# A change to a kernel

A Trainium2 kernel in raw Bass. Each change is traced through the code before it is run; then its result is given, and at the end why.

## The inputs

From the reference program:

~~~python
D_MODEL = 1024
BATCH = 1
SEQ = 256
DEPTH = 2
CHUNK = 64
Q_BLOCK = 128
SSD_HEADS = 16
SSD_HEAD_DIM = 64
SSD_INNER = SSD_HEADS * SSD_HEAD_DIM
SSD_GROUPS = 2
SSD_STATE = 128
SSD_CONV = 4
SSD_CONV_DIM = SSD_INNER + 2 * SSD_GROUPS * SSD_STATE
SB_HEADS = 8
SB_HEAD_DIM = 64
SB_WIDTH = SB_HEADS * SB_HEAD_DIM
MLA_HEADS = 8
MLA_Q_RANK = 256
MLA_KV_RANK = 128
MLA_NOPE = 64
MLA_ROPE = 32
MLA_V = 64
ROPE_THETA = 10000.0
FOX_HEADS = 8
FOX_HEAD_DIM = 64
FOX_WIDTH = FOX_HEADS * FOX_HEAD_DIM
EVEN_IN = SSD_INNER + SSD_CONV_DIM + SSD_HEADS + 3 * SB_WIDTH
EVEN_OUT = SSD_INNER + SB_WIDTH
ODD_IN = MLA_Q_RANK + MLA_KV_RANK + MLA_ROPE + 3 * FOX_WIDTH + FOX_HEADS
ODD_OUT = MLA_HEADS * MLA_V + FOX_WIDTH
MOE_GROUPS = 4
MOE_EXPERTS_PER_GROUP = 4
MOE_EXPERTS = MOE_GROUPS * MOE_EXPERTS_PER_GROUP
MOE_TOP_K = 2
MOE_FF = 256
DEEPNORM_ALPHA = (2.0 * DEPTH) ** 0.25
DEEPNORM_BETA = (8.0 * DEPTH) ** -0.25
LN_EPS = 1e-5
RMS_EPS = 1e-6
N_EVEN = (DEPTH + 1) // 2
def setup_inputs(seed=0):
    out = dict(first_inputs(seed))
    for name, value in second_inputs(seed + 1).items():
        if name != "x":
            out[name + "_2"] = value
    return out
def setup_inputs(seed=0):
    import zlib
    import numpy as np
    out = dict(_drawn_inputs(seed))
    spreads = {}
    factors = {'ev_d_skip': 6.202,
     'ev_norm_g': 2.96,
     'od_q_norm_g': 8.0,
     'od_kv_norm_g': 8.0,
     'moe_b_group': 8.0,
     'moe_b_expert': 4.306,
     'l1_da_q_norm_2': 3.183,
     'l1_da_k_norm_2': 3.714,
     'l1_da_lambda_q1_2': 2.964,
     'l1_da_lambda_q2_2': 3.185,
     'l1_da_subln_2': 3.279,
     'l1_moe_norm_2': 3.969}
    for name, (base, spread) in spreads.items():
        noise = np.random.default_rng([zlib.crc32(name.encode()), seed]).standard_normal(out[name].shape)
        drawn = base * np.exp(spread * noise) if base else spread * noise
        out[name] = __import__('jax').numpy.asarray(drawn.astype(out[name].dtype))
    for name, factor in factors.items():
        out[name] = (out[name] * factor).astype(out[name].dtype)
    return out
~~~

## The kernel

This version passes the check below. Parts that the changes do not touch are left out, as marked.

~~~python
import math
import numpy as np
import concourse.bass as bass
from concourse import mybir
F32 = mybir.dt.float32
F32R = mybir.dt.float32r
I32 = mybir.dt.int32
ALU = mybir.AluOpType
ACT = mybir.ActivationFunctionType
AX = mybir.AxisListType.X
P = 128
D = 1024
S = 256
T = S // P
DC = D // P
# ... lines 16 to 21 left out
HD = 64
SB_W = SB_H * HD
Q_RANK, KV_RANK, NOPE, ROPE, V_DIM = 256, 128, 64, 32, 64
MLA_H = 8
MLA_K = NOPE + ROPE
# ... lines 27 to 34 left out
MOE_E, MOE_GRP = 16, 4
MOE2_E, MOE2_FF = 8, 3584
DENSE_FF = 2816
ALPHA = 4.0 ** 0.25
LN_EPS, RMS_EPS = 1e-5, 1e-6
LAMBDA_INIT = 0.8 - 0.6 * math.exp(-0.3)
NEG = -1.0e30
# ... lines 42 to 49 left out
def build(nc, w, out):
    sems = {}
    def sem(name):
        if name not in sems:
            sems[name] = nc.alloc_semaphore(name)
        return sems[name]
# ... lines 56 to 58 left out
    xT = sb("xT", [P, DC, S])
# ... lines 60 to 78 left out
    psum = [nc.alloc_psum_tensor(f"bank{i}", [P, 512], F32).ap() for i in range(8)]
    par = {}
    par_loads = []
    def param(name, shape, src, dt=F32):
        par[name] = sb("par_" + name, shape, dt)
# ... lines 84 to 162 left out
    FIRST_P, FIRST_O, PHASE, MIXER = {}, {}, {}, {}
    at_p = at_o = 0
    for k, (t, plan, outs) in enumerate((("ev", even_pieces, even_out), ("od", odd_pieces, odd_out),
                                         ("sg", sg_pieces, sg_out), ("da", da_pieces, da_out))):
# ... lines 167 to 169 left out
        PHASE[t] = k
    FIRST_U = {"mla": 0, "fox": MLA_H, "dat": MLA_H + FOX_H}
    ROUTER = {"m0": 0, "m1": 1, "m2": 2}
# ... lines 173 to 177 left out
    for t, plan, outs in (("ev", even_pieces, even_out), ("od", odd_pieces, odd_out), ("sg", sg_pieces, sg_out),
                          ("da", da_pieces, da_out)):
# ... lines 180 to 188 left out
    def vlink(ins, *also):
        counts["dve"] += 1
        ins.then_inc(sem("vector_step"), 1)
        nc.vector.wait_ge(sem("vector_step"), counts["dve"])
        for s in also:
            nc.vector.sem_inc(s, 1)
    V = nc.vector
    arena_used = []
    def minus_abs(dst, x):
        return V.scalar_tensor_tensor(out=dst, in0=x, scalar=-1.0, in1=x, op0=ALU.mult, op1=ALU.min)
# ... lines 199 to 233 left out
    sq, rstd = tiny(T), tiny(T)
# ... lines 235 to 275 left out
                last.then_inc(sem("xt_turned"), 1)
    def to_features_vector(t, gain=None):
        for b in range(DC // 2):
            V.wait_ge(sem("xt_turned"), DC // 2 * PHASE[t] + b + 1)
# ... lines 280 to 287 left out
        for n, (_, kind, g, cols) in enumerate(plan):
# ... lines 289 to 332 left out
    def out_vector(t, mixT, n_pieces, scale, gain=None):
        for g in range(2 * n_pieces):
# ... lines 335 to 342 left out
            ins.then_inc(sem("mixt_read"), 1)
        V.wait_ge(sem("out_piece"), FIRST_O[t] + n_pieces)
        for j in range(T):
            for half in range(2):
                hv = h[:, j, half * 512:(half + 1) * 512]
# ... lines 348 to 374 left out
    def attention_scalar(act, t, units, scale, masked, nbias, probs, sums, probsT):
        U0 = FIRST_U[t]
        for u in range(units + 1):
            if u < units:
# ... lines 379 to 381 left out
                for j, (a, b) in enumerate(((0, 1), (1, 3))):
                    ins = nc.scalar.activation(probs[:, u % 2, a:b, :], masked[:, u % 2, a:b, :], ACT.Exp,
                                               bias=nbias[:, u, j:j + 1], scale=scale, accum_out=sums[:, u, j:j + 1])
                ins.then_inc(sem("at_probs"), 1)
# ... lines 386 to 392 left out
    def attention_vector(t, units, scale, mask_of, masked, nbias, sums, write):
        U0 = FIRST_U[t]
        for u in range(units + 1):
            if u < units:
# ... lines 397 to 401 left out
                for j, (a, b) in enumerate(((0, 1), (1, 3))):
                    vlink(V.tensor_tensor_reduce(out=masked[:, u % 2, a:b, :], in0=z[:, a:b, :], in1=mask[:, a:b, :],
                                                 scale=1.0, scalar=-3.0e38, op0=ALU.add, op1=ALU.max,
                                                 accum_out=nbias[:, u, j:j + 1]))
                vlink(V.tensor_scalar(nbias[:, u, :], nbias[:, u, :], -scale, None, ALU.mult), sem("at_masked"))
# ... lines 407 to 411 left out
    def setup_gpsimd(pool):
        for ap, src in par_loads:
            pool.dma_start(ap, src, allow_slow_non_contiguous=True).then_inc(sem("params_landed"), 16)
# ... lines 415 to 422 left out
        def select(m, op, fill, cm, step, base=0):
# ... lines 424 to 429 left out
        for i in (0, 2):
            select(mask_causal[:, i, :], ALU.is_ge, NEG, 1, -1)
# ... lines 432 to 453 stand in the diff
    xp = xp_flat.rearrange("p (c t) -> p c t", c=CONV_C)
    xc = ca(CONV_C, S)
# ... lines 456 to 557 left out
    def even_scalar(act):
        A = nc.scalar
        n = 0
        for n, (name, _, _, _) in enumerate(even_pieces):
            full_wait(act, "ev", 0, n)
            b0 = psum[2 * (n % 3)]
            if name == "z":
                A.activation(zs[:, 0, n * 512:(n + 1) * 512], b0, ACT.Silu).then_inc(sem("bank0_read"), 1)
            elif name == "xbc":
                c = 4 * (n - 2)
                A.copy(xp[:, c:c + 2, 3:], b0.rearrange("p (c t) -> p c t", c=2)).then_inc(sem("bank0_read"), 1)
            elif name == "dt":
                A.copy(dt_raw[:, 0, :], b0[:, 0:SSD_H]).then_inc(sem("bank0_read"), 1)
# ... lines 571 to 573 left out
            elif name == "k":
                A.copy(sbk[:, 0:2, :], b0.rearrange("p (c t) -> p c t", c=2)).then_inc(sem("bank0_read"), 1)
            else:
                A.copy(sbv[:, 0, :], b0).then_inc(sem("bank0_read"), 1)
# ... lines 578 to 616 left out
    def even_vector(dve):
# ... lines 618 to 651 left out
        vlink(V.scalar_tensor_tensor(out=dt, in0=dt_raw, scalar=0.0, in1=dt_e, op0=ALU.max, op1=ALU.add))
        dve.wait_ge(sem("ev_a_exp"), 1)
        vlink(V.scalar_tensor_tensor(out=da, in0=dt, scalar=-1.0, in1=over(a_neg, 1, T), op0=ALU.mult, op1=ALU.mult),
              sem("ev_da_ready"))
# ... lines 656 to 688 left out
        for j in range(T):
            for half in range(2):
                heads = slice(8 * half, 8 * half + 8)
                cols = slice(512 * half, 512 * half + 512)
# ... lines 693 to 734 left out
        dve.sem_inc(sem("phase_done"), 1)
    carved = [0]
    def parts(name, *shape):
        at = carved[0]
        carved[0] += int(np.prod(shape))
        assert carved[0] <= ARENA
        return parts_at(name, arena_at + 4 * at, *shape)
    def plain(size):
        at = carved[0]
        carved[0] += size
        assert carved[0] <= ARENA
        return arena[:, at:at + size]
    GU_PIECES, DOWN_PIECES = DC // 2, BLK // P
# ... lines 748 to 754 stand in the diff
    junk_row = arena[:, carved[0]:carved[0] + D]
# ... lines 756 to 762 stand in the diff
    ov_x = pieces[:, 0, 0:DC * P].rearrange("p (c t) -> p c t", c=DC)
    ov_y = pieces[:, 0, DC * P:DC * P + D]
    ov_hidT = pieces[:, 1, 0:2 * P].rearrange("p (f t) -> p f t", f=2)
    gates = tiny(T, MOE_E)
    member = tiny(T, 8)
    row_of = tiny(T, 8)
    unit_row, unit_gate = tiny(T), tiny(T, 4)
    row_gate = tiny(4)
    SLOTS = P
# ... lines 772 to 784 stand in the diff
        b0, s0, _, _, nb = FFS[t]
# ... lines 786 to 795 stand in the diff
        def run(i):
            for c in range(1, period + 1):
                fn(make_step(t, u, i, c), make_step(t, u, i, c - 1), make_step(t, u, i, c + 1))
# ... lines 799 to 805 stand in the diff
        return last
    def units(eng, t, unit):
        n = FFS[t][3]
        with eng.Fori(0, n - 1) as u:
# ... lines 810 to 816 left out
    def gate_up_tensor(pe, st, x, pair):
        if pair == 0:
            pe.wait_ge(sem("hid_done"), st["s"] - 1 + CREDIT)
# ... lines 820 to 824 left out
    def turn_tensor(pe, st):
        pe.wait_ge(sem("hid_done"), st["s"] + 1 + CREDIT)
        for f in range(2):
            at = st["par"] * BLK + f * P
            last = nc.tensor.transpose(psum[2][:, at:at + P], hid[:, st["par"], f * P:(f + 1) * P], ident)
        last.then_inc(sem("hid_turned"), 1)
    def down_tensor(pe, st, final=False):
        pe.wait_ge(sem("hidt_split"), st["s"] + 1)
        for f in range(DOWN_PIECES):
            pe.wait_ge(sem("down_split"), DOWN_PIECES * st["G"] + f + 1 + DOWN_CREDIT)
            for half in range(2):
# ... lines 836 to 860 stand in the diff
        for j in range(T):
            nc.tensor.transpose(psum[7][:, j * P:(j + 1) * P], pick_t[:, j, :].bitcast(F32), ident)
        for j in range(T):
            last = nc.tensor.matmul(psum[7][:, 256:260], pick_t[:, j, :].bitcast(F32), unit_gate[:, j, :],
                                    start=(j == 0), stop=(j == T - 1))
# ... lines 866 to 878 stand in the diff
        pe.wait_ge(sem("phase_done"), phase)
# ... lines 880 to 886 stand in the diff
            n = route.shape[2]
            for j in range(T):
                for c in range(DC):
                    last = nc.tensor.matmul(psum[4][:, 32 * j:32 * j + n], xT[:, c, j * P:(j + 1) * P], route[:, c, :],
                                            start=(c == 0), stop=(c == DC - 1))
            last.then_inc(sem("route_logits"), 1)
            pe.wait_ge(sem("route_member"), ROUTER[t] + 1)
            before = keep_strict[:, 0, :]
            nc.tensor.matmul(psum[7][:, 0:8], before, member[:, 0, :], start=True, stop=True)
            nc.tensor.matmul(psum[7][:, 8:16], ones, member[:, 0, :], start=True, stop=False)
            nc.tensor.matmul(psum[7][:, 8:16], before, member[:, 1, :], start=False, stop=True)
# ... lines 898 to 908 stand in the diff
        def step(st, prev, following):
            gate_up_tensor(pe, st, x_of(st), 0)
            turn_tensor(pe, prev)
            gate_up_tensor(pe, st, x_of(st), 1)
            down_tensor(pe, prev, following is None)
# ... lines 914 to 920 stand in the diff
        ff_begin_tensor(pe, t, phase, route)
        q0 = FFS[t][2]
# ... lines 923 to 928 left out
            gate_up_tensor(pe, st, x, 1)
        def step(st, prev, following):
# ... lines 931 to 955 stand in the diff
    def gu_hi_scalar(act, blk, ks):
        for k in ks:
            if k == 0:
                act.wait_ge(sem(f"gu_landed{blk['slot']}"), 32 * blk["uses"])
# ... lines 960 to 962 left out
    def down_hi_scalar(act, blk, f):
        if f == 0:
            act.wait_ge(sem(f"down_landed{blk['slot']}"), 16 * blk["uses"])
        act.wait_ge(sem("down_piece"), DOWN_PIECES * (blk["s"] - 1) + f + 1 + DOWN_USED)
        nc.scalar.copy(dn_hi[:, f, :], ffw_d[:, blk["slot"], f, :]).then_inc(sem("down_hi_ready"), 1)
    def silu_scalar(act, st):
        act.wait_ge(sem("gu_piece"), GU_PIECES * (st["s"] + 1) + GU_USED)
        act.wait_ge(sem("hid_done"), st["s"] - 1 + CREDIT)
        nc.scalar.activation(silu_buf[:, st["par"], :], psum[st["par"]][:, 0:BLK], ACT.Silu).then_inc(sem("silu_done"), 1)
    def hidt_hi_scalar(act, st):
        act.wait_ge(sem("hid_turned"), st["s"] + 1)
        act.wait_ge(sem("down_piece"), DOWN_PIECES * (st["s"] - 1) + DOWN_USED)
        nc.scalar.copy(hidT_hi[:, st["par"]].rearrange("p f t -> p (f t)"),
                       psum[2][:, st["par"] * BLK:(st["par"] + 1) * BLK]).then_inc(sem("hidt_hi_ready"), 1)
    def rows_hi_scalar(act, q):
        for k in range(2):
            act.wait_ge(sem("gathered"), 2 * q + k + 1)
# ... lines 980 to 986 stand in the diff
    def ff_scalar(act, t):
        act.wait_ge(sem("phase_done"), PHASE[t])
        if t in ("ff", "m2"):
            rsqrt_scalar(act, sq, T)
# ... lines 991 to 1001 stand in the diff
            gu_hi_scalar(act, following, (3,))
            down_hi_scalar(act, st, 0)
            down_hi_scalar(act, st, 1)
        if t == "ff":
            def step(st, prev, following):
# ... lines 1007 to 1020 left out
            first = make_step(t, 0, 0, 0)
# ... lines 1022 to 1028 left out
        act.wait_ge(sem("route_masked"), ROUTER[t] + 1)
        nc.scalar.activation(r_e, r_e, ACT.Exp).then_inc(sem("route_exp"), 1)
        q0, nb = FFS[t][2], FFS[t][4]
        def unit(u, final):
            def step(st, prev, following):
# ... lines 1034 to 1039 left out
                silu_scalar(act, st)
                if nxt is not None:
                    gu_hi_scalar(act, nxt, (3,))
# ... lines 1043 to 1051 stand in the diff
        rows_hi_scalar(act, q0)
        begin(make_step(t, 0, 0, 0), make_step(t, 0, 0, 1))
        units(act, t, unit)
        overflow_scalar(act, t)
        if t in ("m0", "m1"):
# ... lines 1057 to 1069 stand in the diff
            rest(gu_lo[:, 2 * k:2 * k + 2, :], ffw_gu[:, blk["slot"], 2 * k:2 * k + 2, :], gu_hi[:, 2 * k:2 * k + 2, :])\
                .then_inc(sem("gu_split"), 1)
    def down_lo_vector(dve, blk, f):
        dve.wait_ge(sem("down_hi_ready"), DOWN_PIECES * blk["G"] + f + 1)
        rest(dn_lo[:, f, :], ffw_d[:, blk["slot"], f, :], dn_hi[:, f, :]).then_inc(sem("down_split"), 1)
    def first_weights_vector(dve, t, ks):
        gu_lo_vector(dve, make_step(t, 0, 0, 0), ks)
    def hidden_vector(dve, st):
        dve.wait_ge(sem("silu_done"), st["s"] + 1)
        up = psum[st["par"]][:, BLK:2 * BLK]
        if st["col"] is None:
            ins = V.tensor_tensor(hid[:, st["par"], :], silu_buf[:, st["par"], :], up, ALU.mult)
        else:
            ins = V.scalar_tensor_tensor(out=hid[:, st["par"], :], in0=silu_buf[:, st["par"], :],
                                         scalar=row_gate[:, st["col"]:st["col"] + 1], in1=up, op0=ALU.mult, op1=ALU.mult)
        ins.then_inc(sem("hid_done"), 1)
    def hidt_lo_vector(dve, st):
        dve.wait_ge(sem("hidt_hi_ready"), st["s"] + 1)
        rest(hidT_lo[:, st["par"]].rearrange("p f t -> p (f t)"), psum[2][:, st["par"] * BLK:(st["par"] + 1) * BLK],
             hidT_hi[:, st["par"]].rearrange("p f t -> p (f t)")).then_inc(sem("hidt_split"), 1)
    def pick_vector(dve, t, u, q):
# ... lines 1091 to 1098 stand in the diff
        ins.then_inc(sem("pick_ready"), 1)
    def rows_lo_vector(dve, q):
        for k in range(2):
            dve.wait_ge(sem("rows_hi_ready"), 2 * q + k + 1)
            rest(xg_lo[:, 4 * k:4 * k + 4, :].rearrange("p c t -> p (c t)"), psum[5 + k],
                 xg_hi[:, 4 * k:4 * k + 4, :].rearrange("p c t -> p (c t)")).then_inc(sem("rows_split"), 1)
    def row_gate_vector(dve, q, s):
        dve.wait_ge(sem("permuted"), q + 1)
# ... lines 1107 to 1113 stand in the diff
            dve.wait_ge(sem("yg_hi_ready"), 2 * q + half + 1)
            cols = slice(half * 512, (half + 1) * 512)
            last = rest(yg_lo[:, cols], psum[3 + half], yg_hi[:, cols])
        last.then_inc(sem("yg_split"), 1)
# ... lines 1118 to 1126 stand in the diff
            def step(st, prev, following):
                if st["tile"]:
                    if following is not None:
# ... lines 1130 to 1141 left out
            first = make_step(t, 0, 0, 0)
# ... lines 1143 to 1147 left out
            dve.wait_ge(sem("down_piece"), DOWN_PIECES * (s0 + 2 * nb) + DOWN_USED)
            for k in range(4):
                hv = h[:, k // 2, (k % 2) * 512:(k % 2 + 1) * 512]
# ... lines 1151 to 1162 left out
        def unit(u, final):
# ... lines 1164 to 1166 left out
            def step(st, prev, following):
# ... lines 1168 to 1174 left out
                if nxt is not None:
                    gu_lo_vector(dve, nxt, (3,))
# ... lines 1177 to 1200 stand in the diff
        if b is None:
            return m
        return m[:, :, bass.ds(b * BLK, BLK)] if axis else m[:, bass.ds(b * BLK, BLK), :]
    def load_gate_up(sp, wg, wu, e, b, slot, landed):
        for k, m in enumerate((wg, wu)):
            sp.dma_start(ffw_gu[:, slot, :, k * BLK:(k + 1) * BLK],
                         block_part(m, e, b, 1).rearrange("a (p c) n -> p (a c) n", c=DC)).then_inc(landed, 16)
# ... lines 1208 to 1210 left out
    def ff_sync(sp, t, wg, wu, wd):
        b0, _, q0, n_units, nb = FFS[t]
# ... lines 1213 to 1221 left out
        def gate_up(u, i, c):
            e, b, n = place(u, i, c)
            slot = (b0 + c) % 2
            sp.wait_ge(sem("gu_split"), GU_PIECES * (b0 + n - 1) + GU_CREDIT)
            load_gate_up(sp, wg, wu, e, b, slot, sem(f"gu_landed{slot}"))
        def down(u, i, c):
            e, b, n = place(u, i, c)
            slot = (b0 + c) % 2
            sp.wait_ge(sem("down_split"), DOWN_PIECES * (b0 + n - 1) + DOWN_CREDIT)
# ... lines 1231 to 1259 left out
    def ov_at(eng, t, u, b, k):
        nb = FFS[t][4]
        return (OV_UNIT[eng] + nb * OV_BLOCK[eng]) * u + OV_BLOCK[eng] * b + k
    def ov_begin(eng, t):
        eng.wait_ge(sem("route_flag"), ROUTER[t] + 1)
        return eng.value_load(flags[0:1, ROUTER[t]:ROUTER[t] + 1], min_val=0, max_val=1)
    def ov_blocks(eng, t, fn):
        nb = FFS[t][4]
# ... lines 1268 to 1273 left out
    def overflow_sync(sp, t, wg, wu, wd):
        flag = ov_begin(sp, t)
        b0, s0, q0, n_units, nb = FFS[t]
        with sp.If(flag > 0):
            sp.wait_ge(sem("gu_split"), GU_PIECES * (b0 + nb * n_units) + GU_CREDIT)
            sp.wait_ge(sem("down_split"), DOWN_PIECES * (b0 + nb * n_units) + DOWN_CREDIT)
            with sp.Fori(0, n_units) as u:
                def load(b):
                    sp.wait_ge(sem(f"ov_dve_{t}"), ov_at("dve", t, u, b, 8))
                    e, col = (4 * u + b, None) if nb == 4 else (u, b)
                    load_gate_up(sp, wg, wu, e, col, 0, sem(f"ov_load_{t}"))
                    load_down(sp, wd, e, col, 0, sem(f"ov_load_{t}"))
                ov_blocks(sp, t, load)
            sp.wait_ge(sem(f"ov_pe_{t}"), ov_at("pe", t, n_units, 0, 0))
    def overflow_tensor(pe, t):
        flag = ov_begin(pe, t)
        n_units, nb = FFS[t][3], FFS[t][4]
        done, dve, act = sem(f"ov_pe_{t}"), sem(f"ov_dve_{t}"), sem(f"ov_act_{t}")
        with pe.If(flag > 0):
            with pe.Fori(0, n_units) as u:
# ... lines 1294 to 1298 left out
                def block_of(b):
                    pe.wait_ge(dve, ov_at("dve", t, u, b, 8))
                    pe.wait_ge(sem(f"ov_load_{t}"), 48 * (nb * u + b + 1))
# ... lines 1302 to 1315 left out
                pe.wait_ge(dve, ov_at("dve", t, u, nb, 8))
# ... lines 1317 to 1328 left out
    def overflow_vector(dve, t):
        flag = ov_begin(dve, t)
        n_units, nb = FFS[t][3], FFS[t][4]
        done, pe = sem(f"ov_dve_{t}"), sem(f"ov_pe_{t}")
        with dve.If(flag > 0):
            with dve.Fori(0, n_units) as u:
                def step(ins, b, k):
                    ins.then_inc(done, 1)
# ... lines 1337 to 1340 left out
                cols = gates[:, :, bass.ds(4 * u, 4)] if nb == 4 else gates[:, :, bass.ds(u, 4)]
# ... lines 1342 to 1346 left out
                for k in range(2):
                    src = psum[5 + k].rearrange("p (c t) -> p c t", c=4)
# ... lines 1349 to 1351 left out
                def block_of(b):
# ... lines 1353 to 1357 left out
                    col = b if nb == 4 else 0
                    for half in range(2):
                        cols = slice(half * 512, (half + 1) * 512)
# ... lines 1361 to 1363 left out
                dve.wait_ge(pe, ov_at("pe", t, u, nb, 3))
                for k in range(4):
                    hv = h[:, k // 2, (k % 2) * 512:(k % 2 + 1) * 512]
                    step(V.tensor_tensor(hv, psum[(3, 4, 5, 6)[k]], hv, ALU.add), nb, 9 + k)
    FFR = {"m0": True, "m1": True, "m2": False}
    logit = tiny(T, 20)
    r_m, r_m2, r_sum, r_g = tiny(T, 1), tiny(T, 1), tiny(T, 1), tiny(T, 1)
    r_eq, r_sc = tiny(T, 8), tiny(T, 8)
    r_grp, r_one, r_two = tiny(T, 4), tiny(T, 8), tiny(T, 8)
    r_e = tiny(T, 12)
# ... lines 1374 to 1377 left out
    def first_max(vals, n, value, onehot):
        vlink(V.tensor_reduce(out=value, in_=vals, axis=AX, op=ALU.max))
        vlink(V.tensor_tensor(r_eq[:, :, 0:n], vals, value.to_broadcast([P, T, n]), ALU.is_equal))
        vlink(V.tensor_tensor(r_sc[:, :, 0:n], r_eq[:, :, 0:n], over(rank[:, 0:n], 1, T), ALU.mult))
        vlink(V.tensor_reduce(out=r_m2, in_=r_sc[:, :, 0:n], axis=AX, op=ALU.max))
        vlink(V.tensor_tensor(onehot, r_sc[:, :, 0:n], r_m2.to_broadcast([P, T, n]), ALU.is_equal))
    def route_vector(dve, t, bias):
        grouped = FFR[t]
        n = 4 if grouped else MOE2_E
        cols = 20 if grouped else MOE2_E
        dve.wait_ge(sem("route_logits"), ROUTER[t] + 1)
        src = psum[4][:, 0:32 * T].rearrange("p (j n) -> p j n", j=T)[:, :, 0:cols]
# ... lines 1390 to 1395 stand in the diff
                                      over(r_grp[:, j, :], 2, 4), ALU.mult))
                vlink(V.tensor_reduce(out=r_sel[:, j, 0:4], in_=r_tmp[:, j].rearrange("p g e -> p e g"), axis=AX,
                                      op=ALU.add))
            vals = r_sel[:, :, 0:4]
# ... lines 1400 to 1427 stand in the diff
        vlink(V.reciprocal(r_sum, r_sum))
        vlink(V.tensor_tensor(r_two[:, :, 0:n], r_two[:, :, 0:n], r_sum.to_broadcast([P, T, n]), ALU.mult))
        if grouped:
# ... lines 1431 to 1433 left out
            for j in range(T):
                vlink(V.tensor_tensor(gates[:, j, :].rearrange("p (g e) -> p g e", g=4), over(r_grp[:, j, :], 2, 4),
                                      over(r_two[:, j, 0:4], 1, 4), ALU.mult))
# ... lines 1437 to 1461 stand in the diff
    fox_q, fox_k, fox_v = ca(4, S), ca(4, S), ca(T, FOX_W)
    c_norm = ca(T, Q_RANK + KV_RANK)
# ... lines 1464 to 1478 left out
    def odd_tensor(pe):
# ... lines 1480 to 1509 left out
        for n in range(8):
            src = (q_cat, k_cat)[n // 4]
# ... lines 1512 to 1547 left out
    def odd_scalar(act):
        A = nc.scalar
        for n, (name, _, _, cols) in enumerate(odd_pieces):
# ... lines 1551 to 1559 left out
            ins.then_inc(sem("bank0_read"), 1)
# ... lines 1561 to 1568 left out
        ins.then_inc(sem("od_qcat"), 1)
# ... lines 1570 to 1584 left out
    def odd_vector(dve):
# ... lines 1586 to 1590 left out
        for n, (name, _, _, cols) in enumerate(odd_pieces):
# ... lines 1592 to 1600 left out
            vlink(ins, sem("bank1_read"))
# ... lines 1602 to 1638 left out
        vlink(V.scalar_tensor_tensor(out=log_f, in0=f_x, scalar=0.0, in1=f_e, op0=ALU.max, op1=ALU.add))
# ... lines 1640 to 1662 left out
        dve.sem_inc(sem("phase_done"), 1)
# ... lines 1664 to 1670 left out
    def sg_tensor(pe):
        t = "sg"
        pe.wait_ge(sem("phase_done"), 4)
        pe.wait_ge(sem("normed"), 1)
# ... lines 1675 to 1694 left out
    def sg_scalar(act):
        rsqrt_scalar(act, sq, T)
        for n in range(8):
            dst = sg_mix if n < 4 else sg_v
# ... lines 1699 to 1703 left out
    def sg_vector(dve):
# ... lines 1705 to 1724 left out
        out_vector("sg", sg_mixT, 4, 1.0)
        dve.sem_inc(sem("phase_done"), 1)
# ... lines 1727 to 1741 stand in the diff
    ca = carver()
    ca(3 * D)
# ... lines 1744 to 1760 left out
    def da_tensor(pe):
        t = "da"
        pe.wait_ge(sem("phase_done"), 6)
        pe.wait_ge(sem("normed"), 3)
# ... lines 1765 to 1786 left out
    def da_scalar(act):
        A = nc.scalar
        rsqrt_scalar(act, sq, T)
        for n in range(6):
            full_wait(act, "da", 0, n)
            dst = da_qk[:, 0].rearrange("p m d -> p (m d)")[:, n * 512:(n + 1) * 512] if n < 4 else \
                da_v[:, 0, (n - 4) * 512:(n - 3) * 512]
            A.copy(dst, psum[2 * (n % 3)]).then_inc(sem("bank0_read"), 1)
        act.wait_ge(sem("da_reduced"), 1)
        A.activation(cs_sin, ang, ACT.Sin)
        A.activation(half_sin, ang, ACT.Sin, scale=0.5).then_inc(sem("da_sines"), 1)
# ... lines 1798 to 1802 left out
    def da_vector(dve):
# ... lines 1804 to 1823 left out
        for n in range(6):
            full_wait(dve, "da", 1, n)
            dst = da_qk[:, 1].rearrange("p m d -> p (m d)")[:, n * 512:(n + 1) * 512] if n < 4 else \
                da_v[:, 1, (n - 4) * 512:(n - 3) * 512]
            vlink(V.tensor_copy(dst, psum[2 * (n % 3) + 1]), sem("bank1_read"))
# ... lines 1829 to 1874 left out
        dve.sem_inc(sem("phase_done"), 1)
# ... lines 1876 to 1905 left out
            moe_tensor(pe, "m0", 1, par["route_w0"])
            odd_tensor(pe)
            moe_tensor(pe, "m1", 3, par["route_w1"])
# ... lines 1909 to 1911 left out
            moe_tensor(pe, "m2", 7, par["route_w2"])
# ... lines 1913 to 1967 left out
~~~

## The check

Each version is built for the chip and then run in the instruction-level simulator with its race detector on. The run must end, and the outputs must be finite and agree with the reference within bounds. A version can fail by a data race, a semaphore race, a deadlock, NaN or inf, wrong values, a read of memory that it has not written, or a refusal by the build. The simulator fills memory that was never written with NaN and refuses most reads of bytes that still belong to an earlier tile.

## Change 1, to the kernel above

~~~diff
--- before.py
+++ after.py
@@ -432,22 +432,17 @@
             select(mask_strict[:, i, :], ALU.is_gt, NEG, -1, 1)
             last = select(keep_strict[:, i, :], ALU.is_gt, 0.0, -1, 1)
         last.then_inc(sem("const_ready"), 1)
-    def zeros_gpsimd(pool):
-        nc.gpsimd.memset(zeros.bitcast(F32), 0.0).then_inc(sem("zeros_ready"), 1)
     def phases_gpsimd(pool):
-        plan = [(0, w["ln1_g"][0], w["ln1_b"][0], None), (1, w["ln2_g"][0], w["ln2_b"][0], "m0"),
-                (2, w["ln1_g"][1], w["ln1_b"][1], None), (3, w["ln2_g"][1], w["ln2_b"][1], "m1"),
-                (4, w["l0_sg_v_norm_2"][0:D], w["l0_sg_v_norm_2"][D:2 * D], None),
-                (5, w["l1_moe_norm_2"], None, "ff"), (7, None, None, "m2")]
-        for phase, a, b, t in plan:
+        plan = [(0, w["ln1_g"][0], w["ln1_b"][0]), (1, w["ln2_g"][0], w["ln2_b"][0]),
+                (2, w["ln1_g"][1], w["ln1_b"][1]), (3, w["ln2_g"][1], w["ln2_b"][1]),
+                (4, w["l0_sg_v_norm_2"][0:D], w["l0_sg_v_norm_2"][D:2 * D]), (5, w["l1_moe_norm_2"], None)]
+        for phase, a, b in plan:
             if phase:
                 pool.wait_ge(sem("phase_done"), phase)
             if a is not None:
                 pool.dma_start(norm_vec[:, 0:D], bcast(a)).then_inc(sem("norm_landed"), 16)
             if b is not None:
                 pool.dma_start(norm_vec[:, D:2 * D], bcast(b)).then_inc(sem("norm_landed"), 16)
-            if t is not None:
-                zeros_gpsimd(pool)
     ca = carver()
     zs = ca(T, SSD_INNER)
     xp_flat = ca(CONV_C * (S + CONV_K - 1))
@@ -748,7 +743,8 @@
     gu_hi, gu_lo = parts("gu_hi", DC, 2 * BLK), parts("gu_lo", DC, 2 * BLK)
     dn_hi, dn_lo = parts("dn_hi", DOWN_PIECES, D), parts("dn_lo", DOWN_PIECES, D)
     tok_at = arena_at + 4 * carved[0]
-    tok_hi, tok_lo = parts("tok_hi", T, D), parts("tok_lo", T, D)
+    tok = plain(T * D).rearrange("p (j d) -> p j d", j=T)
+    plain(T * D)
     xt_hi, xt_lo = parts_at("xt_hi", tok_at, DC, S), parts_at("xt_lo", tok_at + 4 * DC * S, DC, S)
     silu_buf = plain(2 * BLK).rearrange("p (a b) -> p a b", a=2)
     hid = plain(2 * BLK).rearrange("p (a b) -> p a b", a=2)
@@ -756,7 +752,6 @@
     hidT_hi, hidT_lo = parts("hidt_hi", 2, 2, P), parts("hidt_lo", 2, 2, P)
     pick_t = parts("pick_t", T, P)
     pick_r = parts("pick_r", T, P)
-    zeros = parts("zeros", P)
     normed = arena[:, carved[0]:carved[0] + T * D].rearrange("p (j d) -> p j d", j=T)
     yg_hi, yg_lo = parts("yg_hi", D), parts("yg_lo", D)
     xg_hi, xg_lo = parts_at("xg_hi", xt_at, DC, P), parts_at("xg_lo", xt_at + 4 * DC * P, DC, P)
@@ -772,13 +767,13 @@
     FFS = {"m0": (0, 0, 0, MOE_GRP, 4), "m1": (16, 16, 4, MOE_GRP, 4), "ff": (32, 32, 8, 1, DENSE_FF // BLK),
            "m2": (43, 54, 8, MOE2_E, MOE2_FF // BLK)}
     FF_PHASE = {"m0": 0, "m1": 1, "ff": 2, "m2": 3}
+    SCATTER_BANKS = (5, 6, 3, 4)
     CREDIT = 2
     GU_CREDIT = 2 * GU_PIECES
     DOWN_CREDIT = 2 * DOWN_PIECES
     GU_USED, DOWN_USED = GU_PIECES, 2 * DOWN_PIECES
     def credits_tensor(pe):
-        for name in ("hid_done", "scattered", "scatter_read"):
-            pe.sem_inc(sem(name), CREDIT)
+        pe.sem_inc(sem("hid_done"), CREDIT)
         pe.sem_inc(sem("gu_piece"), GU_USED)
         pe.sem_inc(sem("down_piece"), DOWN_USED)
     def make_step(t, u, i, c):
@@ -786,10 +781,11 @@
         if t == "ff":
             blk = b0 + c // 2
             return {"s": s0 + 4 * i + c, "G": blk + 2 * i, "slot": blk % 2, "uses": blk // 2 + i + 1, "par": c % 2,
-                    "col": None, "tile": c % 2}
+                    "col": None, "tile": c % 2, "first": isinstance(i, int) and i == 0 and c < 2}
         return {"s": s0 + nb * u + 2 * i + c, "G": b0 + nb * u + 2 * i + c, "slot": (b0 + c) % 2,
-                "uses": (b0 + c) // 2 + nb // 2 * u + i + 1, "par": c % 2, "col": (2 * i + c if nb == 4 else 0), "tile": 0}
-    def middle(eng, t, u, fn):
+                "uses": (b0 + c) // 2 + nb // 2 * u + i + 1, "par": c % 2, "col": (2 * i + c if nb == 4 else 0), "tile": 0,
+                "first": isinstance(i, int) and i == 0 and c == 0, "q": FFS[t][2] + u}
+    def middle(eng, t, u, fn, peel=False):
         nb = FFS[t][4]
         period, n = (4, 2 * nb) if t == "ff" else (2, nb)
         loops = (n - 2) // period
@@ -799,7 +795,9 @@
         if loops == 1:
             run(0)
         else:
-            with eng.Fori(0, loops) as i:
+            if peel:
+                run(0)
+            with eng.Fori(1 if peel else 0, loops) as i:
                 run(i)
         last = make_step(t, u, loops, 1)
         fn(last, make_step(t, u, loops, 0), None)
@@ -836,25 +834,20 @@
                 cols = slice(half * 512, (half + 1) * 512)
                 last = three_products(psum[3 + 2 * st["tile"] + half],
                                       (hidT_hi[:, st["par"], f, :], hidT_lo[:, st["par"], f, :]),
-                                      (dn_hi[:, f, cols], dn_lo[:, f, cols]), False, final and f == 1)
+                                      (dn_hi[:, f, cols], dn_lo[:, f, cols]), st["first"] and f == 0, final and f == 1)
             last.then_inc(sem("down_piece"), 1)
-    def clear_tensor(banks):
-        for b in banks:
-            for k in range(4):
-                nc.tensor.matmul(psum[b][:, k * P:(k + 1) * P], zeros, zeros, start=(k == 0), stop=False)
     def gather_matmuls():
         for c in range(DC):
             for j in range(T):
-                for k, src in enumerate((tok_lo, tok_hi)):
-                    last = nc.tensor.matmul(psum[5 + c // 4][:, (c % 4) * P:(c % 4 + 1) * P],
-                                            src[:, j, :].rearrange("t (p c) -> t c p", c=DC)[:, c, :], pick_t[:, j, :],
-                                            start=(j == 0 and k == 0), stop=(j == T - 1 and k == 1))
+                last = nc.tensor.matmul(psum[5 + c // 4][:, (c % 4) * P:(c % 4 + 1) * P],
+                                        tok[:, j, :].rearrange("t (p c) -> t c p", c=DC)[:, c, :],
+                                        pick_t[:, j, :].bitcast(F32), start=(j == 0), stop=(j == T - 1))
             if c % 4 == 3:
                 yield last
     def gather_tensor(pe, q):
         pe.wait_ge(sem("pick_ready"), q + 1)
         if not (isinstance(q, int) and q == 0):
-            pe.wait_ge(sem("scatter_read"), 4 * (q - 1) + CREDIT)
+            pe.wait_ge(sem("scatter_read"), 4 * q)
         for last in gather_matmuls():
             last.then_inc(sem("gathered"), 1)
     def permute_tensor(pe, signal):
@@ -866,13 +859,10 @@
         last.then_inc(signal, 1)
     def scatter_tensor(pe, q):
         pe.wait_ge(sem("yg_split"), q + 1)
-        pe.wait_ge(sem("scatter_read"), 4 * q + CREDIT)
         for k in range(4):
             j, half = divmod(k, 2)
-            if k >= 2:
-                pe.wait_ge(sem("scatter_read"), 4 * q + k - 1 + CREDIT)
             for part, src in enumerate((yg_lo, yg_hi)):
-                last = nc.tensor.matmul(psum[5 + k % 2], pick_r[:, j, :], src[:, half * 512:(half + 1) * 512],
+                last = nc.tensor.matmul(psum[SCATTER_BANKS[k]], pick_r[:, j, :], src[:, half * 512:(half + 1) * 512],
                                         start=(part == 0), stop=(part == 1))
             last.then_inc(sem("scattered"), 1)
     def ff_begin_tensor(pe, t, phase, route):
@@ -880,7 +870,7 @@
         src = h
         if t in ("ff", "m2"):
             pe.wait_ge(sem("normed"), PHASE[t] - 3)
-            src = normed
+            src = tok if t == "m2" else normed
         to_features_tensor(pe, t, src)
         pe.wait_ge(sem("xt_ready"), PHASE[t] + 1)
         if route is not None:
@@ -898,11 +888,9 @@
             nc.tensor.matmul(psum[7][:, 16:24], ones, member[:, 0, :], start=True, stop=False)
             nc.tensor.matmul(psum[7][:, 16:24], ones, member[:, 1, :], start=False, stop=True)\
                 .then_inc(sem("route_rows"), 1)
-        pe.wait_ge(sem("zeros_ready"), FF_PHASE[t] + 1)
     def dense_tensor(pe):
         ff_begin_tensor(pe, "ff", 5, None)
-        clear_tensor((3, 4, 5, 6))
-        pe.wait_ge(sem("tok_split"), FF_PHASE["ff"] + 1)
+        pe.wait_ge(sem("xt_split"), 1)
         def x_of(st):
             rows = slice(st["tile"] * P, (st["tile"] + 1) * P)
             return lambda c: (xt_hi[:, c, rows], xt_lo[:, c, rows])
@@ -914,7 +902,7 @@
         first = make_step("ff", 0, 0, 0)
         gate_up_tensor(pe, first, x_of(first), 0)
         gate_up_tensor(pe, first, x_of(first), 1)
-        last = middle(pe, "ff", 0, step)
+        last = middle(pe, "ff", 0, step, True)
         turn_tensor(pe, last)
         down_tensor(pe, last, True)
     def moe_tensor(pe, t, phase, route):
@@ -931,25 +919,25 @@
             gate_up_tensor(pe, st, x, 0)
             turn_tensor(pe, prev)
             gate_up_tensor(pe, st, x, 1)
+            if prev["first"] and not (isinstance(prev["q"], int) and prev["q"] == 0):
+                pe.wait_ge(sem("scatter_read"), 4 * prev["q"])
             down_tensor(pe, prev)
         def unit(u, final):
             q = q0 + u
-            last = middle(pe, t, u, step)
+            last = middle(pe, t, u, step, True)
+            turn_tensor(pe, last)
             if not final:
                 gather_tensor(pe, q + 1)
                 pe.wait_ge(sem("pickr_ready"), q + 1)
                 permute_tensor(pe, sem("permuted"))
-            turn_tensor(pe, last)
             down_tensor(pe, last, True)
             if not final:
                 first_step(u + 1, q + 1)
             scatter_tensor(pe, q)
-            if not final:
-                clear_tensor((3, 4))
-        pe.wait_ge(sem("tok_split"), FF_PHASE[t] + 1)
+        pe.wait_ge(sem("tok_ready"), ROUTER[t] + 1)
         gather_tensor(pe, q0)
+        pe.wait_ge(sem("first_gates"), ROUTER[t] + 1)
         permute_tensor(pe, sem("permuted"))
-        clear_tensor((3, 4))
         first_step(0, q0)
         units(pe, t, unit)
         overflow_tensor(pe, t)
@@ -980,7 +968,8 @@
             nc.scalar.copy(xg_hi[:, 4 * k:4 * k + 4, :].rearrange("p c t -> p (c t)"), psum[5 + k])\
                 .then_inc(sem("rows_hi_ready"), 1)
     def sums_hi_scalar(act, q, last):
-        act.wait_ge(sem("scattered"), 4 * q + CREDIT)
+        if not (isinstance(q, int) and q == 0):
+            act.wait_ge(sem("scattered"), 4 * q)
         act.wait_ge(sem("down_piece"), DOWN_PIECES * (last["s"] + 1) + DOWN_USED)
         for half in range(2):
             nc.scalar.copy(yg_hi[:, half * 512:(half + 1) * 512], psum[3 + half]).then_inc(sem("yg_hi_ready"), 1)
@@ -991,11 +980,16 @@
             act.wait_ge(sem("normed"), PHASE[t] - 3)
         if t == "ff":
             act.wait_ge(sem("xt_ready"), PHASE[t] + 1)
-            src, dst = xT.rearrange("p (j c) t -> p j (c t)", j=2), xt_hi.rearrange("p (j c) t -> p j (c t)", j=2)
-        else:
-            src, dst = (h if t != "m2" else normed), tok_hi
-        for j in range(T):
-            nc.scalar.copy(dst[:, j, :], src[:, j, :]).then_inc(sem("tok_hi_ready"), 1)
+            for j in range(T):
+                nc.scalar.copy(xt_hi[:, 4 * j:4 * j + 4, :], xT[:, 4 * j:4 * j + 4, :]).then_inc(sem("xt_hi_ready"), 1)
+        elif t != "m2":
+            for j in range(T):
+                ins = nc.scalar.copy(tok[:, j, :], h[:, j, :])
+            ins.then_inc(sem("tok_ready"), 1)
+            act.wait_ge(sem("xt_turned"), DC // 2 * (PHASE[t] + 1))
+            for j in range(T):
+                ins = nc.scalar.activation(h[:, j, :], h[:, j, :], ACT.Copy, scale=ALPHA)
+            ins.then_inc(sem("h_scaled"), 1)
         def begin(st, following):
             gu_hi_scalar(act, following, (0, 1, 2))
             silu_scalar(act, st)
@@ -1043,9 +1037,9 @@
                 down_hi_scalar(act, st, 0)
                 down_hi_scalar(act, st, 1)
             last = middle(act, t, u, step)
+            hidt_hi_scalar(act, last)
             if not final:
                 rows_hi_scalar(act, q0 + u + 1)
-            hidt_hi_scalar(act, last)
             sums_hi_scalar(act, q0 + u, last)
             if not final:
                 begin(make_step(t, u + 1, 0, 0), make_step(t, u + 1, 0, 1))
@@ -1057,13 +1051,6 @@
             rsqrt_scalar(act, sq, T)
     def rest(out, x, hi):
         return V.tensor_tensor(out, x, hi.bitcast(F32), ALU.subtract)
-    def tokens_lo_vector(dve, t, src):
-        lo, hi = (xt_lo, xt_hi) if t == "ff" else (tok_lo, tok_hi)
-        if t == "ff":
-            lo, hi = (a.rearrange("p (j c) t -> p j (c t)", j=2) for a in (lo, hi))
-        for j in range(T):
-            dve.wait_ge(sem("tok_hi_ready"), T * FF_PHASE[t] + j + 1)
-            vlink(rest(lo[:, j, :], src[:, j, :], hi[:, j, :]), *([sem("tok_split")] if j else []))
     def gu_lo_vector(dve, blk, ks):
         for k in ks:
             dve.wait_ge(sem("gu_hi_ready"), GU_PIECES * blk["G"] + k + 1)
@@ -1091,8 +1078,11 @@
         if not (isinstance(q, int) and q == 0):
             dve.wait_ge(sem("pick_ready"), q)
         V.tensor_copy(unit_row, row_of[:, :, bass.ds(u, 1)].rearrange("p j a -> p (j a)")).then_inc(sem("unit_picked"), 1)
-        cols = gates[:, :, bass.ds(4 * u, 4)] if t != "m2" else gates[:, :, bass.ds(u, 4)]
-        V.tensor_copy(unit_gate, cols).then_inc(sem("unit_picked"), 1)
+        if isinstance(u, int) and u == 0:
+            V.sem_inc(sem("unit_picked"), 1)
+        else:
+            cols = gates[:, :, bass.ds(4 * u, 4)] if t != "m2" else gates[:, :, bass.ds(u, 4)]
+            V.tensor_copy(unit_gate, cols).then_inc(sem("unit_picked"), 1)
         dve.wait_ge(sem("unit_picked"), 2 * q + 2)
         for j in range(T):
             ins = V.tensor_scalar(pick_t[:, j, :], row_index, unit_row[:, j:j + 1], None, ALU.is_equal)
@@ -1107,7 +1097,8 @@
         dve.wait_ge(sem("hid_done"), s + CREDIT)
         V.tensor_copy(row_gate, psum[7][:, 256:260]).then_inc(sem("rowgate_ready"), 1)
     def pickr_vector(dve, q):
-        dve.wait_ge(sem("scattered"), 4 * q + CREDIT)
+        if not (isinstance(q, int) and q == 0):
+            dve.wait_ge(sem("scattered"), 4 * q)
         V.tensor_copy(pick_r.rearrange("p j t -> p (j t)"), psum[7][:, 0:2 * P]).then_inc(sem("pickr_ready"), 1)
     def sums_lo_vector(dve, q):
         for half in range(2):
@@ -1118,9 +1109,9 @@
     def scatter_vector(dve, q):
         for k in range(4):
             j, half = divmod(k, 2)
-            dve.wait_ge(sem("scattered"), 4 * q + k + 1 + CREDIT)
+            dve.wait_ge(sem("scattered"), 4 * q + k + 1)
             hv = h[:, j, half * 512:(half + 1) * 512]
-            V.tensor_tensor(hv, psum[5 + k % 2], hv, ALU.add).then_inc(sem("scatter_read"), 1)
+            V.tensor_tensor(hv, psum[SCATTER_BANKS[k]], hv, ALU.add).then_inc(sem("scatter_read"), 1)
     def ff_vector(dve, t):
         b0, s0, q0, n_units, nb = FFS[t]
         if t == "ff":
@@ -1177,24 +1168,20 @@
                 down_lo_vector(dve, st, 0)
                 down_lo_vector(dve, st, 1)
             last = middle(dve, t, u, step)
+            hidt_lo_vector(dve, last)
             if not final:
                 rows_lo_vector(dve, q + 1)
-            hidt_lo_vector(dve, last)
-            if not final:
                 row_gate_vector(dve, q + 1, s0 + nb * (u + 1))
             sums_lo_vector(dve, q)
             if not final:
                 begin(make_step(t, u + 1, 0, 0), make_step(t, u + 1, 0, 1), q + 1)
             else:
                 scatter_vector(dve, q)
-        pick_vector(dve, t, 0, q0)
-        first_weights_vector(dve, t, (2, 3))
-        rows_lo_vector(dve, q0)
         row_gate_vector(dve, q0, s0)
         pickr_vector(dve, q0)
         begin(make_step(t, 0, 0, 0), make_step(t, 0, 0, 1), q0)
         units(dve, t, unit)
-        dve.wait_ge(sem("scatter_read"), 4 * (q0 + n_units) + CREDIT)
+        dve.wait_ge(sem("scatter_read"), 4 * (q0 + n_units))
         overflow_vector(dve, t)
     def block_part(m, e, b, axis):
         m = m.unsqueeze(0) if e is None else m[bass.ds(e, 1)]
@@ -1390,6 +1377,8 @@
         if grouped:
             vlink(V.tensor_tensor(logit, src, over(bias, 1, T), ALU.add))
             first_max(logit[:, :, 0:4], 4, r_m, r_grp)
+            vlink(V.memset(member[:, :, 4:8], 0.0))
+            vlink(V.tensor_copy(member[:, :, 0:4], r_grp), sem("route_member"))
             vlink(V.tensor_tensor(r_e[:, :, 0:4], logit[:, :, 0:4], r_m.to_broadcast([P, T, 4]), ALU.subtract))
             for j in range(T):
                 vlink(V.tensor_tensor(r_tmp[:, j], logit[:, j, 4:20].rearrange("p (g e) -> p g e", g=4),
@@ -1400,28 +1389,36 @@
         else:
             vlink(V.tensor_copy(r_sel, src))
             vals = r_sel
-        first_max(vals, n, r_m, r_one[:, :, 0:n])
-        vlink(V.tensor_tensor(r_e[:, :, 4:4 + n], vals, r_m.to_broadcast([P, T, n]), ALU.subtract))
-        vlink(V.scalar_tensor_tensor(out=r_two[:, :, 0:n], in0=r_one[:, :, 0:n], scalar=NEG, in1=vals,
-                                     op0=ALU.mult, op1=ALU.add))
+        def best_two():
+            first_max(vals, n, r_m, r_one[:, :, 0:n])
+            vlink(V.scalar_tensor_tensor(out=r_two[:, :, 0:n], in0=r_one[:, :, 0:n], scalar=NEG, in1=vals,
+                                         op0=ALU.mult, op1=ALU.add))
+            first_max(r_two[:, :, 0:n], n, r_g, r_sc[:, :, 0:n])
+            vlink(V.tensor_tensor(r_one[:, :, 0:n], r_one[:, :, 0:n], r_sc[:, :, 0:n], ALU.add))
+        def exponents():
+            vlink(V.tensor_tensor(r_e[:, :, 4:4 + n], vals, r_m.to_broadcast([P, T, n]), ALU.subtract))
+            if not grouped:
+                vlink(V.tensor_copy(r_e[:, :, 0:4], r_e[:, :, 4:8]), sem("route_masked"))
+            else:
+                vlink(V.memset(r_e[:, :, 8:12], 0.0), sem("route_masked"))
         if not grouped:
-            vlink(V.tensor_copy(r_e[:, :, 0:4], r_e[:, :, 4:8]))
-        else:
-            vlink(V.memset(r_e[:, :, 8:12], 0.0))
-        first_max(r_two[:, :, 0:n], n, r_g, r_sc[:, :, 0:n])
-        vlink(V.tensor_tensor(r_one[:, :, 0:n], r_one[:, :, 0:n], r_sc[:, :, 0:n], ALU.add), sem("route_masked"))
-        if grouped:
-            vlink(V.memset(member[:, :, 4:8], 0.0))
-            vlink(V.tensor_copy(member[:, :, 0:4], r_grp), sem("route_member"))
-        else:
+            best_two()
             vlink(V.tensor_copy(member, r_one), sem("route_member"))
+            exponents()
         dve.wait_ge(sem("route_rows"), ROUTER[t] + 1)
         rows = psum[7][:, 0:16].rearrange("p (j n) -> p j n", j=T)
         vlink(V.scalar_tensor_tensor(out=row_of, in0=rows, scalar=1.0, in1=member, op0=ALU.add, op1=ALU.mult))
         vlink(V.tensor_scalar(row_of, row_of, -1.0, None, ALU.add))
+        pick_vector(dve, t, 0, FFS[t][2])
         vlink(V.tensor_reduce(out=r_sum[:, 0], in_=psum[7][:, 16:24], axis=AX, op=ALU.max))
+        if grouped:
+            best_two()
+            exponents()
+        first_weights_vector(dve, t, (0, 1))
+        rows_lo_vector(dve, FFS[t][2])
         vlink(V.tensor_scalar(r_sum[:, 0], r_sum[:, 0], SLOTS + 0.5, None, ALU.is_gt))
         vlink(V.tensor_copy(flags[:, ROUTER[t]:ROUTER[t] + 1], r_sum[:, 0]), sem("route_flag"))
+        first_weights_vector(dve, t, (2, 3))
         dve.wait_ge(sem("route_exp"), ROUTER[t] + 1)
         vlink(V.tensor_tensor(r_two[:, :, 0:n], r_e[:, :, 4:4 + n], r_one[:, :, 0:n], ALU.mult))
         vlink(V.tensor_reduce(out=r_sum, in_=r_two[:, :, 0:n], axis=AX, op=ALU.add))
@@ -1437,25 +1434,24 @@
         else:
             vlink(V.memset(gates[:, :, 8:16], 0.0))
             vlink(V.tensor_copy(gates[:, :, 0:8], r_two))
+        vlink(V.tensor_copy(unit_gate, gates[:, :, 0:4]), sem("first_gates"))
     def moe_first_vector(dve, t, i):
         to_features_vector(t)
-        tokens_lo_vector(dve, t, h)
-        for j in range(T):
-            vlink(V.tensor_scalar(h[:, j, :], h[:, j, :], ALPHA, None, ALU.mult))
-        first_weights_vector(dve, t, (0, 1))
         route_vector(dve, t, par[f"route_b{i}"])
+        dve.wait_ge(sem("h_scaled"), i + 1)
         ff_vector(dve, t)
         dve.wait_ge(sem("norm_landed"), 32 * (2 * i + 2))
         layer_norm()
         dve.sem_inc(sem("phase_done"), 1)
     def normed_vector(t, gain=None):
+        dst = tok if t == "m2" else normed
         rms_scale(h, junk_row, D, rstd)
         for j in range(T):
             last = [sem("normed")] if j else []
             if gain is None:
-                vlink(V.tensor_scalar(normed[:, j, :], h[:, j, :], rstd[:, j:j + 1], None, ALU.mult), *last)
+                vlink(V.tensor_scalar(dst[:, j, :], h[:, j, :], rstd[:, j:j + 1], None, ALU.mult), *last)
             else:
-                vlink(V.scalar_tensor_tensor(out=normed[:, j, :], in0=h[:, j, :], scalar=rstd[:, j:j + 1], in1=gain,
+                vlink(V.scalar_tensor_tensor(out=dst[:, j, :], in0=h[:, j, :], scalar=rstd[:, j:j + 1], in1=gain,
                                              op0=ALU.mult, op1=ALU.mult), *last)
     ca = carver()
     c_tok = ca(T, Q_RANK + KV_RANK + ROPE)
@@ -1727,15 +1723,17 @@
     def dense_vector(dve):
         normed_vector("ff")
         to_features_vector("ff", par["l0_ffn_norm_2"])
-        tokens_lo_vector(dve, "ff", xT.rearrange("p (j c) t -> p j (c t)", j=2))
+        for j in range(T):
+            dve.wait_ge(sem("xt_hi_ready"), j + 1)
+            vlink(rest(xt_lo[:, 4 * j:4 * j + 4, :], xT[:, 4 * j:4 * j + 4, :], xt_hi[:, 4 * j:4 * j + 4, :]),
+                  *([sem("xt_split")] if j else []))
         ff_vector(dve, "ff")
         dve.sem_inc(sem("phase_done"), 1)
     def moe_second_vector(dve):
         dve.wait_ge(sem("norm_landed"), 176)
         normed_vector("m2", norm_vec[:, 0:D])
+        dve.sem_inc(sem("tok_ready"), 1)
         to_features_vector("m2")
-        tokens_lo_vector(dve, "m2", normed)
-        first_weights_vector(dve, "m2", (0, 1))
         route_vector(dve, "m2", None)
         ff_vector(dve, "m2")
         dve.sem_inc(sem("phase_done"), 1)
~~~

### Trace

1. Hunks in order.
- setup/phases_gpsimd: the `zeros` memset, `zeros_ready` and the phase 7 entry go; the `norm_vec` loads stay.
- Arena: `tok_hi`/`tok_lo` become plain F32 `tok` plus a spare T*D; `zeros` goes.
- Constants: `SCATTER_BANKS = (5, 6, 3, 4)`; the credits on `scattered` and `scatter_read` go.
- make_step/middle: `first` and `q` keys; `peel` runs trip 0 outside the loop.
- down_tensor: `start` from `first`; `clear_tensor` goes.
- gather: one F32 product; the `scatter_read` target changes.
- scatter: four banks; its `scatter_read` waits go.
- ff_begin/dense/moe tensor: `tok` source for m2, `xt_split`, `tok_ready`, `first_gates`, a new wait before the first down, `turn_tensor` before the gather.
- ACT: `sums_hi_scalar` target, `xt_hi_ready`, `tok` copy, `h` scaling, `hidt_hi` before rows.
- DVE: `tokens_lo_vector` goes; `pick_vector`, `pickr_vector`, `scatter_vector` and the unit order change; routing is reordered; normed, dense and m2 follow.

2. Arena: does anything grow? `plain(T * D)` twice takes 2*T*D words, as two `parts` of T*D did. `zeros` frees P words. `xt_hi`/`xt_lo` keep `tok_at`. No growth.

3. Zeros: with the memset gone, the wait on `zeros_ready` in `ff_begin_tensor` goes too, and both users (`clear_tensor`) go. Closed.

4. Does `start` fall on exactly the first down of each bank? For m0, nb=4, loops=(4-2)//2=1, so `run(0)`: prev is c=0 (first true), then c=1 (false). The tail uses i=1, so false. For m2, nb=14, loops=6: `run(0)` peeled, `Fori(1, 6)` has a register i, so false. For ff, n=22, loops=5: `run(0)` gives c=0 (tile 0, banks 3,4) and c=1 (tile 1, banks 5,6) true, later ones false; the tail with i=5 is false. Each half is its own bank, and `st["first"] and f == 0` marks one group start. The Trainium skill says `first_mm` clears the bank's bits and overwrites, so no clearing matmul is needed. The body of `three_products` is left out, but it already takes start and stop arguments. Closed.

5. F32 gather: `tok[:, j, :]` against `pick_t[:, j, :].bitcast(F32)`; both operands are 4-byte SBUF, as in the permute. Per c, j=0 starts and j=1 accumulates; the next c clears bits only, not data, and works on other columns. Closed.

6. Who writes `tok` before the first read? For m0/m1 ACT copies both rows from `h` and increments `tok_ready`; PE waits `ROUTER[t] + 1`, that is 1 and 2. For m2, DVE writes through `vlink` and then `dve.sem_inc(sem("tok_ready"), 1)` gives 3. The ACT scaling of `h` waits `xt_turned` for PE's transposes; DVE waits `h_scaled` at i + 1 before `ff_vector`. The order holds.

7. Routing. `member` is written before `route_member`. `r_e` is complete in `exponents()` before `route_masked`, and `r_m` survives the second `first_max`, whose value goes to `r_g`. `pick_vector` for u=0 increments `unit_picked` twice, once on the copy and once from `V.sem_inc`, meeting 2*q+2 only after both. `unit_gate` is written before `first_gates`, which PE awaits before the permute; the permute overwrites bank 7 only after `r_sum` has read it. Closed.

8. Startup cycle? DVE signals `pick_ready` and `route_masked` before `rows_lo_vector`. ACT, past `route_masked`, runs Exp and then `rows_hi_scalar(act, q0)`. PE's `gather_tensor(pe, q0)` needs `tok_ready` and `pick_ready`, with q0=0 skipping `scatter_read`. No cycle appears in the printed lines.

9. Now the steady-state counts. Increments: `scatter_tensor` adds 4 to `scattered` per unit; `scatter_vector` adds 4 to `scatter_read` per unit, each after `dve.wait_ge(sem("scattered"), 4 * q + k + 1)`. With the credits gone, after unit q has scattered both stand at 4(q+1). `sums_hi_scalar` and `pickr_vector` wait `4 * q`, which units 0 to q-1 supply. `prev["first"]` waits `4 * prev["q"]` before overwriting banks 3 and 4, also the earlier units. These agree: each old target with CREDIT subtracted.

10. `gather_tensor`: old `4 * (q - 1) + CREDIT`, new `4 * q`. Subtracting the credit would give 4*(q-1), so the target has risen by 4. Is that reachable? The call in `unit` is `gather_tensor(pe, q + 1)`, so the target there is 4*(q+1): the reads of unit q itself must all be done.

11. PE's order in `unit`, non-final: `middle`, `turn_tensor(pe, last)`, `gather_tensor(pe, q + 1)`, `permute_tensor`, `down_tensor(pe, last, True)`, `first_step(u + 1, q + 1)`, `scatter_tensor(pe, q)`. Unit 0 of m0: q=0, and the gather waits `scatter_read` >= 4. At that point no `scatter_tensor` has been issued, so `scattered` is 0 and `scatter_vector(dve, 0)` cannot pass its first wait for 1. `scatter_read` is 0. PE stands in front of the very scatter that must raise it.

12. Is there another supply? `credits_tensor` now credits only `hid_done`, `gu_piece` and `down_piece`. The only printed increment of `scatter_read` is in `scatter_vector`, gated on `scattered`, whose only printed increment is in `scatter_tensor`. The old scheme also balanced exactly: before `gather(q+1)` the old count was 4q+2 and the old target 4q+2. Nothing is left over to provide four more.

13. Can PE skip this gather? `if not final` guards it, and `units` runs `Fori(0, n - 1)` with n = 4 for m0. The middle of `units` is left out, but the `final` argument and `first_step(u + 1, q + 1)` make the non-final form the one for units before the last. The guard `isinstance(q, int) and q == 0` does not apply to q+1, which is at least 1.

14. Other engines: ACT waits in `rows_hi_scalar(act, q0 + 1)` for `gathered` 3; DVE waits in `rows_lo_vector` for `rows_hi_ready`. The last down never issues, so `yg_split` never comes either. Every engine stops behind PE.

15. Remaining places. Scatter into banks 3 and 4 needs the sums read first: `yg_split` comes from DVE's last subtract, which itself waited `yg_hi_ready` for both halves. Scatter into 5 and 6 follows the gather and the row copies through `first_step`'s x reads, though part of that function is left out. In dense, `xt_hi_ready` waits 1 and 2 match two ACT copies, and `xt_split` reaches 1 once. No earlier printed fault appears.

16. The deciding fault is the gather's wait. It is met in m0, unit 0, on every schedule, since the target 4 needs a scatter queued later on the same in-order engine. No race or refusal was found ahead of it. The forecast is a deadlock.

Verdict before the run: it deadlocks (chance of passing: 3 in 100).

### Result

The version deadlocked.

~~~text
DeadlockException: Deadlock detected!
simulate(): machine quiescent with 43 timeline(s) still parked — deadlock:
  core 0 I-11442: parked on SemWait { wait: SyncWait { sync_type: semaphore, id: 105, ant_name: Some("gu_split"), wait_mode: sem_ge_reg, wait_value: None, wait_reg: Some("SP_tmp_101") }, receive_overhead_ns: 0 }
  core 0 I-1754: parked on SemWait { wait: SyncWait { sync_type: semaphore, id: 174, ant_name: Some("scatter_read"), wait_mode: sem_ge_reg, wait_value: None, wait_reg: Some("PE_tmp_1751") }, receive_overhead_ns: 29 }
  core 0 I-6111: parked on SemWait { wait: SyncWait { sync_type: semaphore, id: 169, ant_name: Some("gathered"), wait_mode: sem_ge_reg, wait_value: None, wait_reg: Some("Activation_tmp_6053") }, receive_overhead_ns: 8 }
[cut]
~~~

## Trying a fix

Steps 10 to 12 found this: I-1754 is PE parked on `scatter_read` (174), I-6111 ACT parked on `gathered`; the message is cut. `4 * q` in `gather_tensor` set it off. The repair must demand only units before q - 1: `4 * (q - 1)`, the old target less `CREDIT`.

~~~diff
--- before.py
+++ after.py
@@ -848,5 +848,5 @@
         pe.wait_ge(sem("pick_ready"), q + 1)
         if not (isinstance(q, int) and q == 0):
-            pe.wait_ge(sem("scatter_read"), 4 * q)
+            pe.wait_ge(sem("scatter_read"), 4 * (q - 1))
         for last in gather_matmuls():
             last.then_inc(sem("gathered"), 1)
~~~

The gather for q + 1 then waits for 4 * q reads, whose scatters PE issued in earlier units, and unit q's scatter reuses banks 5 and 6 only after `yg_split`, which follows the row reads on DVE. The first target is 0, which is no negative count. The risk is a later fault that the deadlock hid, in the left-out unit lines or in the values; it seems small. Chance of passing: 90 in 100.

The patched version passed the check.

The run confirms that the lowered target ends the deadlock and that no second fault lay behind it in the simulator; the patched version was not run on a chip. It cures the fault: within a phase the gather for q + 1 still waits for the reads of units 0 to q - 1, and from the phase's second unit on the scatter of unit q - 1 is the last use of banks 5 and 6 before it. The first gather of m1 or m2 asks for one unit less than was scattered, but PE is there behind `phase_done`, which DVE raises only after its wait for every scatter read. Nothing of the change is given up, and no other printed wait needs mending.

## Why change 1 failed

The deciding rule is that a wait whose only supply depends on work behind it in the same instruction stream never ends; it follows from the code, where PE calls `gather_tensor(pe, q + 1)` before `scatter_tensor(pe, q)` in the non-final `unit`. Before the change, the target `4 * (q - 1) + CREDIT` asked, at that call, only for the reads of earlier units, and the credit in `credits_tensor` balanced it. The Trainium skill's page on hangs names unsatisfiable waits as a kernel-level cause, so a chip would hang too (not run).

The trace in hindsight. The forecast was right, by the right cause: steps 10 and 11 decided it, and step 12's balance of the old scheme recounts correctly.

Step 3 is false in "both users (`clear_tensor`)": that is one function, with three printed calls removed, one in dense and two in moe; the conclusion stands.

Step 9's "each old target with CREDIT subtracted" does not fit the `prev["first"]` wait, which change 1 added and which has no old target; its value `4 * prev["q"]` is still one that earlier units supply.

Step 13 leaned on the left-out middle of `units`, step 15 on the left-out part of `first_step`, and step 4 on the left-out body of `three_products`. The message confirms the semaphores of the PE and Activation waits, not their counts; the patch, which alters only the wait in `gather_tensor`, shows which PE wait it was; DVE's wait in step 14 is not among its uncut lines. The patched version keeps the peeled start, F32 gather and four scatter banks, so the conclusions of steps 4, 5 and 15 are borne out in the simulator.

To carry over. When the initial credits on a semaphore, or the targets of its waits, change, recompute every wait at its call site with the argument actually passed (here q + 1), and check that the needed increments do not depend on work later in the same engine's stream.
